# A change to a kernel

A Trainium2 kernel in raw Bass. Each change is traced through the code before it is run; then its result is given, and at the end why.

## The inputs

From the reference program:

~~~python
D_MODEL = 1024
BATCH = 1
SEQ = 1024
DEPTH = 1
DEC_BATCH = 8
DEC_SEQ = 16
PAST_LEN = 256
CHUNK = 64
EPS = 1e-6
NEG_INF = -1e30
N_HEADS_A = 8
N_KV_A = 2
GROUP_A = N_HEADS_A // N_KV_A
HEAD_DIM_A = 64
WINDOW = 128
WIN_CHUNKS = WINDOW // CHUNK
BAND = (WIN_CHUNKS + 1) * CHUNK
N_HEADS_B = 4
DK_B = 128
DV_B = 256
Q_A = N_HEADS_A * HEAD_DIM_A
KV_A = N_KV_A * HEAD_DIM_A
Q_B = N_HEADS_B * DK_B
V_B = N_HEADS_B * DV_B
D_IN = Q_A + 2 * KV_A + 2 * Q_B + 2 * V_B + 2 * D_MODEL
SPLITS = (Q_A,
          Q_A + KV_A,
          Q_A + 2 * KV_A,
          Q_A + 2 * KV_A + Q_B,
          Q_A + 2 * KV_A + 2 * Q_B,
          Q_A + 2 * KV_A + 2 * Q_B + V_B,
          Q_A + 2 * KV_A + 2 * Q_B + 2 * V_B)
N_KEYS = 128
N_EXPERTS = N_KEYS * N_KEYS
PEER_HEADS = 8
PEER_QDIM = 256
PEER_HALF = PEER_QDIM // 2
PEER_TOPK = 16
PEER_BLOCK = 128
kernel_name = 'streaming_swa_retention_peer_step'
_drawn_inputs = setup_inputs
def setup_inputs(seed: int = 0) -> dict:
    key = jax.random.key(seed)
    ks = jax.random.split(key, 20)
    f32 = jnp.float32
    def nrm(k, shape, scale):
        return jax.random.normal(k, shape, f32) * scale
    return {
        'x_prompt': nrm(ks[0], (BATCH, SEQ, D_MODEL), 1.0),
        'x_sample': nrm(ks[1], (DEC_BATCH, DEC_SEQ, D_MODEL), 1.0),
        'cache_swa_k': nrm(ks[2], (DEPTH, DEC_BATCH, WINDOW, N_KV_A, HEAD_DIM_A), 1.0),
        'cache_swa_v': nrm(ks[3], (DEPTH, DEC_BATCH, WINDOW, N_KV_A, HEAD_DIM_A), 1.0),
        'state_ret': nrm(ks[4], (DEPTH, DEC_BATCH, N_HEADS_B, DK_B, DV_B), 0.5),
        'norm_mix': 1.0 + nrm(ks[5], (DEPTH, D_MODEL), 0.01),
        'w_in': nrm(ks[6], (DEPTH, D_MODEL, D_IN), D_MODEL ** -0.5),
        'b_gate': nrm(ks[7], (DEPTH, 2 * D_MODEL), 0.02),
        'attn_sinks': nrm(ks[8], (DEPTH, N_HEADS_A), 0.5),
        'w_branch_a': nrm(ks[9], (DEPTH, Q_A, D_MODEL), Q_A ** -0.5),
        'w_branch_b': nrm(ks[10], (DEPTH, V_B, D_MODEL), V_B ** -0.5),
        'w_out': nrm(ks[11], (DEPTH, D_MODEL, D_MODEL), D_MODEL ** -0.5),
        'norm_ffn': 1.0 + nrm(ks[12], (DEPTH, D_MODEL), 0.01),
        'peer_w_q': nrm(ks[13], (DEPTH, D_MODEL, PEER_HEADS * PEER_QDIM), D_MODEL ** -0.5),
        'peer_sub_k1': nrm(ks[14], (DEPTH, N_KEYS, PEER_HALF), PEER_HALF ** -0.5),
        'peer_sub_k2': nrm(ks[15], (DEPTH, N_KEYS, PEER_HALF), PEER_HALF ** -0.5),
        'peer_u': nrm(ks[16], (DEPTH, N_EXPERTS, D_MODEL), D_MODEL ** -0.5),
        'peer_v': nrm(ks[17], (DEPTH, N_EXPERTS, D_MODEL), PEER_HEADS ** -0.5),
        'norm_final': 1.0 + nrm(ks[18], (D_MODEL,), 0.01),
    }
def setup_inputs(seed=0):
    import zlib
    import numpy as np
    out = dict(_drawn_inputs(seed))
    spreads = {}
    factors = {'norm_mix': 3.317,
     'b_gate': 5.9,
     'attn_sinks': 33.064,
     'norm_ffn': 12.088,
     'norm_final': 33.398}
    for name, (base, spread) in spreads.items():
        noise = np.random.default_rng([zlib.crc32(name.encode()), seed]).standard_normal(out[name].shape)
        drawn = base * np.exp(spread * noise) if base else spread * noise
        out[name] = jnp.asarray(drawn.astype(out[name].dtype))
    for name, factor in factors.items():
        out[name] = (out[name] * factor).astype(out[name].dtype)
    return out
~~~

## The kernel

This version passes the check below. Parts that the changes do not touch are left out, as marked.

~~~python
import math
from contextlib import ExitStack
import concourse.bass as bass
import numpy as np
from concourse import mybir
P = 128
D = 1024
KT = D // P
SEQ, DEC_B, DEC_S = 1024, 8, 16
NB = 1 + SEQ // P
CHUNK, WINDOW, EPS, NEG = 64, 128, 1e-6, -1e30
HA, KV, GRP, HD = 8, 2, 4, 64
HB, DK, DV = 4, 128, 256
QA, KA, VA, QB, KB, VB, RG, GA, GB, D_IN = (0, 512, 640, 768, 1280, 1792, 2816, 3840, 4864, 5888)
WT = 16
WC = D_IN // WT
NKEY, PH, TOPK = 128, 8, 16
# ... lines 18 to 24 stand in the diff
f32 = mybir.dt.float32
u32 = mybir.dt.uint32
ALU = mybir.AluOpType
ACT = mybir.ActivationFunctionType
AX = mybir.AxisListType
def shape_tables():
# ... lines 31 to 36 left out
    row = np.arange(P)
    ks = np.arange(WINDOW + DEC_S)[None, :]
    alibi_s = -slopes[row // DEC_S][:, None] * np.abs(WINDOW + (row % DEC_S)[:, None] - ks)
# ... lines 40 to 55 left out
class Steps:
    def __init__(self, eng, sem, base=0):
        self.eng, self.sem, self.base, self.n = eng, sem, base, 0
    def did(self, ins):
        ins.then_inc(self.sem, 1)
        self.n += 1
    def settle(self):
        self.eng.wait_ge(self.sem, self.base + self.n)
DVE_B = 2
# ... lines 65 to 67 left out
STEPS_B = STEPS_C + 2 * DVE_C
STEPS_P = STEPS_B + (NB - 2) * DVE_B
def trunk_kernel(nc, t, o):
    V, S, G, T = nc.vector, nc.scalar, nc.gpsimd, nc.tensor
    ctx = ExitStack()
    with ctx:
        def sb(stack, name, shape, dt=f32):
            return stack.enter_context(nc.sbuf_tensor(name, shape, dt))
        def sem(name):
            return ctx.enter_context(nc.semaphore(name))
        def dram(name, shape, dt=f32):
            return nc.dram_tensor(name, shape, dt, kind="Internal").ap()
        z_d = dram("z_d", (NB * P, D_IN))
        x1_d = dram("x1_d", (NB * P, D))
        h2_d = dram("h2_d", (NB * P, D))
# ... lines 83 to 88 stand in the diff
        def bank(b, n=1):
            return ps[:, b:b + n, :].rearrange("p b n -> p (b n)")
        def rows(ap, blk):
            return ap[bass.ds(blk * P, P), :] if not isinstance(blk, int) else ap[blk * P:(blk + 1) * P, :]
        s_xt, s_x, s_g, s_kv = sem("s_xt"), sem("s_x"), sem("s_g"), sem("s_kv")
        s_w = [sem(f"s_w{i}") for i in range(2)]
        s_ssq, s_ms, s_sq, s_rstd, s_xg = sem("s_ssq"), sem("s_ms"), sem("s_sq"), sem("s_rstd"), sem("s_xg")
        s_mm, s_zact = sem("s_mm"), sem("s_zact")
        s_zst = [sem(f"s_zst{i}") for i in range(2)]
        s_pool, s_z1 = sem("s_pool"), sem("s_z1")
# ... lines 99 to 103 left out
        with ExitStack() as a:
# ... lines 105 to 108 left out
            ssq = sb(a, "ssq", [P, NB])
            junk = sb(a, "junk", [P, 2, D])
            with nc.Block() as block:
                @block.sync
                def _(sp):
# ... lines 114 to 123 left out
                    for q in range(4):
                        sp.wait_ge(s_zact, 2 * (WT // 4) * (q + 1))
                        cols = slice(q * (WT // 4) * WC, (q + 1) * (WT // 4) * WC)
# ... lines 127 to 129 left out
                def _(act):
# ... lines 131 to 138 left out
                    for n in range(WT):
                        for b in range(2):
                            m = 2 * n + b
                            act.wait_ge(s_mm, m + 1)
                            S.activation((Z1 if b else Z)[:, n * WC:(n + 1) * WC], ps[:, m % AB, 0:WC], ACT.Copy, scale=rstd[:, b:b + 1]).then_inc(s_zact, 1)
                @block.vector
                def _(v):
# ... lines 146 to 150 left out
                    V.tensor_scalar(ssq[:], ssq[:], 1.0 / D, EPS, ALU.mult, ALU.add).then_inc(s_ms, 1)
# ... lines 152 to 154 left out
                def _(pe):
                    pe.wait_ge(s_xg, KT)
                    for n in range(WT):
# ... lines 158 to 168 left out
        names = ("z1 z1b zq z2 xld t1 qkv scores sm_s sm_m sm_mx sm_neg sm_d es exp den rden prob pt ptc oat "
                 "oatc st atm ro rok kvp stn stats var rs rstd yn silu ysil yt ytc ga gates ya mixa "
                 "mixb mix mixt mixtc wo x1 ssq2 ms2 sq2 r2 h2 x1st h2st keep kdec").split()
        s = {n: sem("b_" + n) for n in names}
        s_bw, s_bt, s_cache, s_stl, s_sto = sem("b_weights"), sem("b_tables"), sem("b_cache"), sem("b_state_in"), sem("b_state_out")
        s_copy, s_samp, s_wb, s_fin = sem("b_cache_copy"), sem("b_sample_tables"), sem("b_wb_wo"), sem("b_final_rows")
        s_zero, s_qm, s_kdm, s_sread, s_supd, s_smm = sem("b_zero"), sem("b_qm"), sem("b_kdm"), sem("b_sread"), sem("b_supd"), sem("b_smm")
# ... lines 176 to 184 stand in the diff
                ("Pr", [HA, 2 * P]),
                ("PT", [HA, 2, P]),
# ... lines 187 to 189 left out
        with first as b_:
# ... lines 191 to 212 left out
            def load_mixers(sp, blk, half):
                sp.dma_start(mixers[half], rows(z_d[:, 0:RG], blk)).then_inc(s["z1b" if half else "z1"], 16)
# ... lines 215 to 340 left out
                V.tensor_tensor(X[:], X[:], bank(6, 2), ALU.add).then_inc(s["x1"], 1)
# ... lines 342 to 348 left out
            with nc.Block() as block:
# ... lines 350 to 454 left out
                def _(v):
# ... lines 456 to 464 left out
                    diag = bass.AP(tensor=qm[:].tensor, offset=qm[:].offset,
# ... lines 466 to 553 left out
        def dve_block(v, blk, half, merge):
# ... lines 555 to 560 left out
            q.then_inc(s["kdec"], 1)
            step.did(V.tensor_copy(va[:, 1], z(VA, P, half)))
            v.wait_ge(s["t1"], blk + 1)
# ... lines 564 to 570 stand in the diff
            V.scalar_tensor_tensor(Pr[:, :, 0:P], sc[:, :, 0:P], HD ** -0.5, alibi_c[:] if blk == 1 else alibi[:, :, 0:P], ALU.mult, ALU.add).then_inc(s["sm_s"], 1)
            v.wait_ge(s["st"], blk + 1)
# ... lines 573 to 594 stand in the diff
            for h in range(HB):
                q = V.scalar_tensor_tensor(st[:, h, :], st[:, h, :], math.exp(P * LOG_DECAY[h]),
                                           ps[:, 4 + h // 2, (h % 2) * DV:(h % 2 + 1) * DV], ALU.mult, ALU.add)
# ... lines 598 to 602 left out
        def z(lo, n, half=0):
            if lo < VB:
                return zqk[:, lo:lo + n]
            return zv[:, half, lo - VB:lo - VB + n] if lo < RG else gates[:, lo - RG:lo - RG + n]
        def load_keys_part(sp, blk):
            sp.dma_start(zqk[:], rows(z_d[:, 0:VB], blk)).then_inc(s["zq"], 16)
        def load_values_part(sp, blk):
            sp.dma_start(zv[:, blk % 2], rows(z_d[:, VB:RG], blk)).then_inc(s[HALF[blk % 2]], 16)
# ... lines 611 to 613 left out
        def load_gates(sp, blk):
            sp.dma_start(gates[:], rows(z_d[:, RG:], blk)).then_inc(s["z2"], 16)
# ... lines 616 to 641 left out
        IXD1 = sb(mid, "IXD1", [P, NK], u32)
        GD1 = sb(mid, "GD1", [P, NK])
        with ExitStack() as b_:
# ... lines 645 to 648 left out
            def dve_point(v, blk, j):
                pass
            with nc.Block() as block:
# ... lines 652 to 663 left out
                def _(g):
                    g.wait_ge(s_wb, 16 * 5)
                    g.sem_inc(s_pool, 1)
# ... lines 667 to 684 left out
                def _(v):
# ... lines 686 to 691 left out
                    dve_gate(v, 1)
                    dve_merge(v, 1)
                    dve_residual(v, 1)
# ... lines 695 to 705 stand in the diff
                ("VV", [16, TOPK], f32), ("II", [16, TOPK], u32), ("IF", [16, TOPK], f32), ("CA", [PH, TOPK * TOPK], f32),
                ("BV", [PH, TOPK], f32), ("BP", [PH, TOPK], u32), ("AU", [2, NK], u32), ("AF", [2, NK], f32),
                ("I12", [2, NK], f32), ("IX", [NK], u32), ("GT", [PH, TOPK], f32), ("GS", [PH], f32), ("IXD", [NK], u32),
                ("GD", [NK], f32), ("DOT", [NK], f32), ("GE", [NK], f32), ("WG", [NK], f32), ("nf", [D], f32), ("m4", [4], f32))]
        def load_search(sp):
            sp.dma_start(kt[:, 0], t["sub_k1t"]).then_inc(s_cw, 16)
            sp.dma_start(kt[:, 1], t["sub_k2t"]).then_inc(s_cw, 16)
            sp.dma_start(io[:], t["iota16"]).then_inc(s_cw, 16)
            for k in range(KT):
                sp.dma_start(wq[:, k], t["peer_w_q"][k * P:(k + 1) * P, :]).then_inc(s_cw, 16)
# ... lines 716 to 739 left out
        def act_keys_second(act, blk):
# ... lines 741 to 746 left out
            S.activation((SC1 if blk else SC)[:].rearrange("p k n -> p (k n)"), bank(4, 4), ACT.Copy).then_inc(c["v1"], 1)
# ... lines 748 to 750 left out
        def act_gelu(act, blk, grp):
            act.wait_ge(d["act"], PH * blk + grp + 1)
            cols = slice(grp * UG, (grp + 1) * UG)
            S.activation(GE[:, cols], DOT[:, cols], ACT.Gelu_apprx_tanh).then_inc(d["gelu"], 1)
        def act_norm(act, blk):
            act.wait_ge(d["y"], blk + 1)
# ... lines 757 to 767 stand in the diff
                if (kind, n % UG) == ("u", 0) and grp == PH - 1:
                    g.wait_ge(d["ixl"], blk + 1)
# ... lines 770 to 776 stand in the diff
        def dve_maxima(vals, src, lo, n, step):
            for i in range(n):
                q = V.max(vals[:, i, lo:lo + 8], src[:, i, :])
            step.did(q)
        def dve_places(pos, vals, src, lo, n):
            for i in range(n):
                q = V.max_index(pos[:, i, lo:lo + 8], vals[:, i, lo:lo + 8], src[:, i, :])
# ... lines 784 to 789 left out
        def dve_keys(part, v, blk, step):
# ... lines 791 to 794 left out
            elif part == 5:
                v.wait_ge(c["scc"], blk + 2)
# ... lines 797 to 845 left out
            elif part == 19:
                v.wait_ge(c["ge"], blk + 1)
                V.tensor_reduce(GS[:], GT[:], op=ALU.add, axis=AX.X).then_inc(c["gsum"], 1)
# ... lines 849 to 851 left out
                V.tensor_tensor(GT[:], GT[:], GS[:].unsqueeze(2).to_broadcast([P, PH, TOPK]), ALU.mult).then_inc(c["gate"], 1)
        def dve_hand_over(v, blk):
            v.wait_ge(c["gate"], blk + 1)
            V.tensor_copy((GD1 if blk else GD)[:], GT[:].rearrange("p h k -> p (h k)")).then_inc(d["gtc"], 1)
        def dve_hand_over_places(v, blk):
            v.wait_ge(c["idx"], blk + 1)
            V.tensor_copy(IXD[:, 0:NK - UG], IX[:, 0:NK - UG]).then_inc(d["ixd"], 1)
        def dve_hand_over_last_places(v):
            V.tensor_copy(IXD[:, NK - UG:], IX[:, NK - UG:]).then_inc(d["ixl"], 1)
        FIRST_PART = 7
        def dve_experts(v, blk, more):
            if more:
                step = Steps(v, s_vstep, STEPS_C + DVE_C * (blk + 1))
            v.wait_ge(s_h2, 16)
            v.wait_ge(d["gtc"], blk + 2)
            for n in range(2 * NK):
                kind, grp = ORDER[n // UG]
                k = grp * UG + n % UG
                if more and n % (UG // 2) == 0:
                    part = n // (UG // 2) - FIRST_PART
                    if 0 <= part < PARTS:
                        dve_keys(part, v, blk + 1, step)
                if kind == "v" and n % UG == 0:
                    cols = slice(grp * UG, (grp + 1) * UG)
                    v.wait_ge(d["gelu"], PH * blk + grp + 1)
                    V.tensor_tensor(WG[:, cols], GE[:, cols], GD[:, cols], ALU.mult).then_inc(d["wgt"], 1)
                    v.wait_ge(d["wgt"], PH * blk + grp + 1)
                    if more and grp == PH - 1:
# ... lines 880 to 886 stand in the diff
                    V.tensor_tensor_reduce(out=row, in0=row, in1=H2[:], scale=1.0, scalar=0.0, op0=ALU.mult,
                                           op1=ALU.add, accum_out=DOT[:, k:k + 1]).then_inc(d["freed"], 1)
                    if n % UG == UG - 1:
                        v.wait_ge(d["freed"], 2 * NK * blk + RING + n + 1)
                        v.sem_inc(d["act"], 1)
                elif k < 2:
                    V.tensor_scalar(ACC[:, k], row, WG[:, k:k + 1], None, ALU.mult).then_inc(d["freed"], 1)
                else:
                    v.wait_ge(d["freed"], 2 * NK * blk + RING + n - 1)
                    V.scalar_tensor_tensor(ACC[:, k % 2], row, WG[:, k:k + 1], ACC[:, k % 2], ALU.mult, ALU.add).then_inc(d["freed"], 1)
            v.wait_ge(d["freed"], 2 * NK * blk + RING + 2 * NK)
            V.tensor_tensor(ACC[:, 0], ACC[:, 0], ACC[:, 1], ALU.add).then_inc(d["accz"], 1)
# ... lines 899 to 910 stand in the diff
                wq = sb(q_, "wq_s", [P, KT, PH * 256])
                Q = sb(q_, "Q_s", [P, 16, P])
                qT = sb(q_, "qT_s", [P, 16, P])
            ring = sb(m, "ring_s", [P, RING, D])
            ACC = sb(m, "ACC_s", [P, 2, D])
# ... lines 916 to 929 stand in the diff
                    sp.dma_start(H[:], rows(h2_d, 0)).then_inc(c["hld"], 16)
                    load_search(sp)
# ... lines 932 to 935 left out
                    sp.dma_start(nf[:], t["norm_final"].to_broadcast([P, D])).then_inc(d["nf"], 16)
                    sp.wait_ge(c["ht"], 1)
                    sp.dma_start(H[:], rows(h2_d, 1)).then_inc(c["hld"], 16)
                    sp.wait_ge(c["v1"], 3)
# ... lines 940 to 948 stand in the diff
                @block.tensor
                def _(pe):
                    pe.wait_ge(s_cw, 16 * (KT + 3))
# ... lines 952 to 955 left out
                    for tile in range(WT):
                        pe.wait_ge(s_w[tile % 2], 16 * (WT // 4) + 16 * (tile // 2) + 16)
                        for b in range(PB):
                            n = tile * PB + b
                            pe.wait_ge(s_zact, 2 * WT + n + 1)
# ... lines 961 to 965 left out
                def _(act):
                    act.sem_inc(c["v1"], 1)
                    act.sem_inc(s_zact, AB)
# ... lines 969 to 971 left out
                    for n in range(WT * PB):
                        if n == GATES_AT:
                            act_gates(act, 0)
                        if n == GATES1_AT:
# ... lines 976 to 981 stand in the diff
                        act.wait_ge(s_mm, 2 * WT + n + 1)
                        S.activation(zo[:, tile % 2, b, :], ps[:, n % AB, 0:WC], ACT.Copy, scale=rstd[:, b + 2:b + 3]).then_inc(s_zact, 1)
# ... lines 984 to 989 stand in the diff
                @block.vector
                def _(v):
                    v.sem_inc(c["scc"], 1)
                    v.sem_inc(d["gtc"], 1)
                    v.sem_inc(d["freed"], RING)
# ... lines 995 to 997 left out
                    v.wait_ge(s_cw, 16 * (KT + 3))
                    v.wait_ge(d["nf"], 16)
# ... lines 1000 to 1002 left out
                    assert step.n == DVE_C, step.n
                    dve_hand_over(v, 0)
# ... lines 1005 to 1010 stand in the diff
                    g.sem_inc(d["pool"], 1)
# ... lines 1012 to 1024 stand in the diff
            PT, HO = over(Pr, yT)
            ru = sb(b_, "ru", [P, PG, D])
            rv = sb(b_, "rv", [P, PG, D])
            AC1 = sb(b_, "AC1", [P, D])
# ... lines 1029 to 1039 stand in the diff
                    v.wait_ge(s_ring[8 + k % PG], BASE_R + 16 * (k // PG + 1))
# ... lines 1041 to 1063 stand in the diff
                S.activation(GE1[:, set_columns(i)], DOT1[:, set_columns(i)], ACT.Gelu_apprx_tanh).then_inc(d["gelu"], 1)
            def pool_values(g, grp):
                if grp:
                    g.wait_ge(d["accz"], BASE_V + grp * PG)
# ... lines 1068 to 1082 stand in the diff
                    load_keys_part(sp, 2)
# ... lines 1084 to 1089 stand in the diff
                    for src, dst in ((KA, o["kp"]), (VA, o["vp"])):
                        sp.dma_start(dst, z_d[(NB - 1) * P:, src:src + P]).then_inc(s_copy, 16)
                    for blk in range(2, NB):
# ... lines 1093 to 1098 left out
                        if blk > 2:
                            sp.wait_ge(s["mixt"], blk)
                            load_gates(sp, blk)
                            sp.wait_ge(s["x1"], blk)
                            sp.dma_start(rows(x1_d, blk - 1), X[:]).then_inc(s["x1st"], 16)
                            sp.wait_ge(s["h2"], blk)
                            sp.dma_start(rows(h2_d, blk - 1), HO[:]).then_inc(s["h2st"], 16)
                            sp.wait_ge(s["x1st"], 16 * blk)
# ... lines 1107 to 1113 stand in the diff
                    sp.dma_start(rows(x1_d, NB - 1), X[:]).then_inc(s["x1st"], 16)
                    sp.wait_ge(s["h2"], NB)
                    sp.dma_start(rows(h2_d, NB - 1), HO[:]).then_inc(s["h2st"], 16)
                    sp.wait_ge(d["yo"], 2)
                    sp.dma_start(rows(o["y"], 1), ru[:, 2]).then_inc(d["yst"], 16)
                    sp.wait_ge(s["x1st"], 16 * NB)
                    sp.wait_ge(s["h2st"], 16 * NB)
                    sp.wait_ge(d["yst"], 16 * 2)
                    sp.wait_ge(s_sto, 16 * HB + 16)
                    sp.wait_ge(s_copy, 16 * 6)
# ... lines 1124 to 1137 stand in the diff
                    pe_block(pe, 2, 0, False)
                    pe.wait_ge(s_wb, 16 * 8)
                    for blk in range(3, NB):
# ... lines 1141 to 1146 left out
                def _(act):
# ... lines 1148 to 1156 left out
                    S.activation(ru[:, 2], AC1[:], ACT.Square, accum_out=m41[:, 0:1]).then_inc(d["ssq"], 1)
                    act.wait_ge(d["ms"], 2)
                    S.activation(m41[:, 2:3], m41[:, 1:2], ACT.Sqrt).then_inc(d["sq"], 1)
# ... lines 1160 to 1177 stand in the diff
                    V.tensor_scalar(m41[:, 1:2], m41[:, 0:1], 1.0 / D, EPS, ALU.mult, ALU.add).then_inc(d["ms"], 1)
                    v.wait_ge(d["sq"], 2)
                    V.reciprocal(m41[:, 3:4], m41[:, 2:3]).then_inc(d["r"], 1)
                    v.wait_ge(d["r"], 2)
                    v.wait_ge(d["nf"], 32)
                    V.scalar_tensor_tensor(ru[:, 2], AC1[:], m41[:, 3:4], ru[:, 1], ALU.mult, ALU.mult).then_inc(d["yo"], 1)
        mid.close()
        RS = 8
        GK = 2
        GR, DR = 8, 4
        e = {n: c[n] for n in "hld ht htc q qc qt qtc sc v1 scc hcp".split()}
        e |= {n: d[n] for n in "gelu gtc ixd ixl y ssq ms sq r yo yst x1 nf".split()}
# ... lines 1190 to 1198 stand in the diff
        with ExitStack() as m:
            kt, io, H, hT, SC, VV, II, IF, CA, BV, BP, AU, AF, I12, IX, GT, GS, IXD, GD, DOT, GE, WG, nf, m4 = search_buffers(m, "_p")
            wq = sb(m, "wq", [P, KT, PH * 256])
            Q = sb(m, "Q", [P, 16, P])
            qT = sb(m, "qT", [P, 16, P])
            ring = sb(m, "ring", [P, RS, 2 * D])
# ... lines 1205 to 1208 left out
            gdi = sb(m, "gdi", [P, GR, P])
# ... lines 1210 to 1282 left out
            def act_diagonals(act, blk, g):
                cols = slice(g * GK, (g + 1) * GK)
# ... lines 1285 to 1398 left out
                V.tensor_copy(IXD[:, 0:NK - UG], IX[:, 0:NK - UG]).then_inc(e["ixd"], 1)
            def dve_hand_last(v, blk):
                V.tensor_copy(IXD[:, NK - UG:], IX[:, NK - UG:]).then_inc(e["ixl"], 1)
# ... lines 1402 to 1404 left out
                V.tensor_copy(GD[:], GT[:].rearrange("p h k -> p (h k)")).then_inc(e["gtc"], 1)
# ... lines 1406 to 1411 left out
                V.tensor_scalar(m4[:, 1:2], m4[:, 0:1], 1.0 / D, EPS, ALU.mult, ALU.add).then_inc(e["ms"], 1)
# ... lines 1413 to 1416 left out
                V.scalar_tensor_tensor(X1[:], ACC[:], m4[:, 3:4], nf[:], ALU.mult, ALU.mult).then_inc(e["yo"], 1)
            def dve_values(v, blk, before, more):
                if more is not None:
                    step = Steps(v, s_vstep, BEFORE["step"] + DVE_P * (more - 1))
                v.wait_ge(e["hcp"], BEFORE["hcp"] + blk)
                for k in range(NK):
                    row = ring[:, k % RS, 0:D]
# ... lines 1424 to 1443 left out
            with nc.Block() as block:
# ... lines 1445 to 1487 left out
                def _(act):
# ... lines 1489 to 1492 left out
                    with act.Fori(FB + 1, NB - 2) as blk:
# ... lines 1494 to 1499 left out
                def _(v):
                    v.sem_inc(e["diag"], GR)
                    v.wait_ge(s_cw, 32 * (KT + 3))
                    v.wait_ge(e["nf"], BEFORE["nf"] + 16)
                    step = Steps(v, s_vstep, STEPS_P)
# ... lines 1505 to 1510 left out
                    with v.Fori(FB + 1, NB - 2) as blk:
# ... lines 1512 to 1514 left out
                    dve_sum(v, NB - 1)
                    dve_mean(v, NB - 1)
                    dve_out(v, NB - 1)
                @block.gpsimd
                def _(g):
                    g.wait_ge(s_uv, 32 * (NEXP // P))
                    g.sem_inc(d["pool"], 1)
                    with g.Fori(FB, NB) as blk:
                        g.wait_ge(e["ixd"], BEFORE["ixd"] + blk)
                        g.sem_inc(d["pool"], 1)
                        for n in range(NK):
                            if n % GK == 0:
                                g.wait_ge(e["free"], BEFORE["free"] + NK * (blk - 1) + n + GK - RS)
                                g.sem_inc(d["pool"], 1)
                            if n == NK - UG:
                                g.wait_ge(e["ixl"], BEFORE["ixl"] + blk)
                                g.sem_inc(d["pool"], 1)
                            g.indirect_dma_start(ring[:, n % RS, :], None, uv_d,
                                                 bass.IndirectOffsetOnAxis(ap=IXD[:, n:n + 1], axis=0)).then_inc(s_ring[n % RS], 16)
def kernel(**inputs):
# ... lines 1535 to 1542 left out
    a = {
        "x": x, "x_t": x.T,
        "w_in": w_in.reshape(KT, P, WT, WC).transpose(2, 1, 0, 3).reshape(WT * P, KT * WC),
# ... lines 1546 to 1571 left out
~~~

## The check

Each version is built for the chip and then run in the instruction-level simulator with its race detector on. The run must end, and the outputs must be finite and agree with the reference within bounds. A version can fail by a data race, a semaphore race, a deadlock, NaN or inf, wrong values, a read of memory that it has not written, or a refusal by the build. The simulator fills memory that was never written with NaN and refuses most reads of bytes that still belong to an earlier tile.

## Change 1, to the kernel above

~~~diff
--- before.py
+++ after.py
@@ -18,7 +18,8 @@
 NEXP = NKEY * NKEY
 NK = PH * TOPK
 EARLY = 1
-TABLE_BS, TABLE_E, TABLE_CS = 44, 88, 128
+TABLE_BS, TABLE_E, TABLE_S, TABLE_CS = 22, 40, 60, 72
+AHEAD = 48
 RING = 16
 LOW = -3.0e38
 LOG_DECAY = [math.log1p(-(2.0 ** (-5.0 - h))) for h in range(HB)]
@@ -83,6 +84,7 @@
         idx_d = dram("idx_d", (NB * P, NK), u32)
         gate_d = dram("gate_d", (NB * P, NK))
         uv_d = dram("uv_d", (NEXP, 2 * D))
+        ac_d = dram("ac_d", (P, D))
         ps = ctx.enter_context(nc.psum_tensor("ps", [P, 8, 512], f32))
         ident = sb(ctx, "ident", [P, P])
         s_const = sem("s_const")
@@ -176,9 +178,12 @@
         s_vstep, s_qbd, s_tab = sem("b_dve_step"), sem("b_qbd"), sem("b_prompt_tables")
         s_uv = sem("b_uv_table")
         def pool_table(g, lo, hi):
-            with g.Fori(lo, hi) as part:
-                g.dma_start(uv_d[bass.ds(part * P, P), 0:D], rows(t["peer_u"], part)).then_inc(s_uv, 16)
-                g.dma_start(uv_d[bass.ds(part * P, P), D:], rows(t["peer_v"], part)).then_inc(s_uv, 16)
+            for part in range(lo, hi):
+                if part >= 2:
+                    g.wait_ge(s_uv, 32 * (part - 1))
+                    g.sem_inc(s_pool, 1)
+                g.dma_start(uv_d[part * P:(part + 1) * P, 0:D], rows(t["peer_u"], part)).then_inc(s_uv, 16)
+                g.dma_start(uv_d[part * P:(part + 1) * P, D:], rows(t["peer_v"], part)).then_inc(s_uv, 16)
         def block_buffers(b_, tag):
             return [sb(b_, n + tag, [P] + shape) for n, shape in (
                 ("X", [D]),
@@ -564,7 +569,6 @@
             V.tensor_tensor(qdT[:].rearrange("p h n -> p (h n)"), bank(1), into[:].rearrange("p h n -> p (h n)"), ALU.mult)
             V.tensor_copy(qbT[:].rearrange("p h n -> p (h n)"), bank(1))
             V.tensor_copy(kaT[:, 1], ps[:, 3, 0:P]).then_inc(s["qkv"], 1)
-            dve_point(v, blk, 0)
             v.wait_ge(s["scores"], blk + 1)
             sc = ps[:, 0:4, :].rearrange("p b (h n) -> p (b h) n", h=2)
             V.scalar_tensor_tensor(Pr[:, :, P:], sc[:, :, P:], HD ** -0.5, alibi[:, :, P:], ALU.mult, ALU.add)
@@ -573,22 +577,19 @@
             V.tensor_tensor(atm[:].rearrange("p h n -> p (h n)"), bank(6), intra[:].rearrange("p h n -> p (h n)"), ALU.mult).then_inc(s["atm"], 1)
             dve_softmax(v, blk, 2 * P, sink[:], step)
             dve_probs(v, blk, 2 * P)
+            dve_point(v, blk, 0)
             dve_point(v, blk, 1)
-            dve_point(v, blk, 2)
             if merge:
                 dve_merge(v, blk - 1)
             v.wait_ge(s["pt"], blk + 1)
             V.tensor_copy(PT[:, 4:8].rearrange("p h c n -> p (h c n)"), bank(2, 2)).then_inc(s["ptc"], 1)
-            dve_point(v, blk, 3)
+            dve_point(v, blk, 2)
             v.wait_ge(s["oat"], blk + 1)
             V.tensor_copy(oaT[:].rearrange("p j n -> p (j n)"), bank(0)).then_inc(s["oatc"], 1)
             V.tensor_copy(kaT[:, 0], kaT[:, 1])
             V.tensor_copy(va[:, 0], va[:, 1]).then_inc(s["keep"], 1)
             dve_retention_norm(v, blk, 2, step)
-            dve_point(v, blk, 4)
-            dve_point(v, blk, 5)
-            if blk == NB - 1:
-                dve_point(v, blk, 6)
+            dve_point(v, blk, 3)
             if merge:
                 dve_residual(v, blk - 1)
             v.wait_ge(s["kvp"], blk)
@@ -695,11 +696,12 @@
                     dve_norm2(v, 1)
         c = {n: sem("c_" + n) for n in "hld ht hcp htc q qc qt qtc sc scc v1 cand b2 ab abf idxf idx gd ge gsum gr gate".split()}
         d = {n: sem("d_" + n) for n in "x1 nf freed gelu act wgt accz y ssq ms sq r yo yst ixl ixd pool gtc".split()}
-        s_cw, s_cgate, s_h2 = sem("c_weights"), sem("c_carry"), sem("c_h2")
+        s_cw, s_cgate, s_h2, s_ac = sem("c_weights"), sem("c_carry"), sem("c_h2"), sem("c_ahead")
         s_ring = [sem(f"d_ring{i}") for i in range(RING)]
         UG = NK // PH
         ORDER = [("u", 0)] + [x for g in range(1, PH) for x in (("u", g), ("v", g - 1))] + [("v", PH - 1)]
-        USES = 2 * NK // RING
+        ORDER1 = [("u", 0), ("u", 1), ("v", 0), ("u", 2), ("v", 1), ("v", 2)]
+        USES, USES1 = 2 * NK // RING, 2 * AHEAD // RING
         def search_buffers(stack, tag):
             return [sb(stack, n + tag, [P] + shape, dt) for n, shape, dt in (
                 ("kt", [2, NKEY], f32), ("io", [TOPK], f32), ("H", [D], f32), ("hT", [KT, P], f32), ("SC", [16, NKEY], f32),
@@ -757,11 +759,11 @@
             S.activation(ACC[:, 1], ACC[:, 0], ACT.Square, accum_out=m4[:, 0:1]).then_inc(d["ssq"], 1)
             act.wait_ge(d["ms"], blk + 1)
             S.activation(m4[:, 2:3], m4[:, 1:2], ACT.Sqrt).then_inc(d["sq"], 1)
-        def pool_gathers(g, blk):
+        def pool_gathers(g, blk, order, index):
             g.wait_ge(d["ixd"], blk + 1)
             g.sem_inc(d["pool"], 1)
-            for n in range(2 * NK):
-                kind, grp = ORDER[n // UG]
+            for n in range(len(order) * UG):
+                kind, grp = order[n // UG]
                 if n % 4 == 0:
                     g.wait_ge(d["freed"], 2 * NK * blk + n + 4)
                     g.sem_inc(d["pool"], 1)
@@ -770,7 +772,7 @@
                     g.sem_inc(d["pool"], 1)
                 k = grp * UG + n % UG
                 gather = g.indirect_dma_start(ring[:, n % RING, :], None, t["peer_u"] if kind == "u" else t["peer_v"],
-                                              bass.IndirectOffsetOnAxis(ap=IXD[:, k:k + 1], axis=0))
+                                              bass.IndirectOffsetOnAxis(ap=index[:, k:k + 1], axis=0))
                 gather.then_inc(s_ring[n % RING], 16)
         def carry(v):
             v.sem_inc(s_cgate, 1)
@@ -880,7 +882,7 @@
                         dve_hand_over(v, blk + 1)
                 if more and n == 2 * NK - UG // 2:
                     v.wait_ge(c["idx"], blk + 2)
-                    V.tensor_copy(IXD1[:], IX[:])
+                    V.tensor_copy(IXD1[:], IX[:]).then_inc(d["ixd"], 1)
                 row = ring[:, n % RING, :]
                 v.wait_ge(s_ring[n % RING], USES * 16 * blk + 16 * (n // RING + 1))
                 if kind == "u":
@@ -899,12 +901,38 @@
             v.wait_ge(d["accz"], blk + 1)
             v.wait_ge(d["x1"], 16 * blk + 16)
             V.tensor_tensor(ACC[:, 0], ACC[:, 0], X1[:], ALU.add).then_inc(d["y"], 1)
+        def dve_norm(v, blk):
             v.wait_ge(d["ssq"], blk + 1)
             V.tensor_scalar(m4[:, 1:2], m4[:, 0:1], 1.0 / D, EPS, ALU.mult, ALU.add).then_inc(d["ms"], 1)
             v.wait_ge(d["sq"], blk + 1)
             V.reciprocal(m4[:, 3:4], m4[:, 2:3]).then_inc(d["r"], 1)
             v.wait_ge(d["r"], blk + 1)
             V.scalar_tensor_tensor(X1[:], ACC[:, 0], m4[:, 3:4], nf[:], ALU.mult, ALU.mult).then_inc(d["yo"], 1)
+        def dve_experts_ahead(v):
+            v.wait_ge(s_h2, 32)
+            v.wait_ge(d["gtc"], 3)
+            base = 2 * NK + RING
+            for n in range(2 * AHEAD):
+                kind, grp = ORDER1[n // UG]
+                k = grp * UG + n % UG
+                if kind == "v" and n % UG == 0:
+                    cols = slice(grp * UG, (grp + 1) * UG)
+                    v.wait_ge(d["gelu"], PH + grp + 1)
+                    V.tensor_tensor(WG[:, cols], GE[:, cols], GD1[:, cols], ALU.mult).then_inc(d["wgt"], 1)
+                    v.wait_ge(d["wgt"], PH + grp + 1)
+                row = ring[:, n % RING, :]
+                v.wait_ge(s_ring[n % RING], USES * 16 + 16 * (n // RING + 1))
+                if kind == "u":
+                    V.tensor_tensor_reduce(out=row, in0=row, in1=H2A, scale=1.0, scalar=0.0, op0=ALU.mult,
+                                           op1=ALU.add, accum_out=DOT[:, k:k + 1]).then_inc(d["freed"], 1)
+                    if n % UG == UG - 1:
+                        v.wait_ge(d["freed"], base + n + 1)
+                        v.sem_inc(d["act"], 1)
+                elif k == 0:
+                    V.tensor_scalar(ACCA, row, WG[:, k:k + 1], None, ALU.mult).then_inc(d["freed"], 1)
+                else:
+                    v.wait_ge(d["freed"], base + n)
+                    V.scalar_tensor_tensor(ACCA, row, WG[:, k:k + 1], ACCA, ALU.mult, ALU.add).then_inc(d["freed"], 1)
         with ExitStack() as m:
             kt, io, H, hT, SC, VV, II, IF, CA, BV, BP, AU, AF, I12, IX, GT, GS, IXD, GD, DOT, GE, WG, nf, m4 = search_buffers(m, "_s")
             with ExitStack() as q_:
@@ -916,14 +944,15 @@
             X1 = sb(m, "X1_s", [P, D])
             H2 = sb(m, "H2_s", [P, D])
             SC1 = sb(m, "SC1_s", [P, 16, NKEY])
+            H2A, ACCA = [SC1[:, 8 * i:8 * i + 8, :].rearrange("p k n -> p (k n)") for i in range(2)]
             PB = NB - 2
             xg = sb(m, "xg", [P, KT, PB * P])
             w = sb(m, "w", [P, 2, KT, WC])
             zo = sb(m, "zo", [P, 2, PB, WC])
             z_t = z_d[2 * P:, :].rearrange("(b p) c -> p b c", p=P)
-            GATES_AT, GATES1_AT = 12, 70
+            GATES_AT, GATES1_AT = 4, 56
             def gelu_at(n):
-                return (n - 16) // 12 if 16 <= n < 16 + 12 * PH and (n - 16) % 12 == 0 else None
+                return (n - 11) // 11 if 11 <= n < 11 + 11 * PH and (n - 11) % 11 == 0 else None
             with nc.Block() as block:
                 @block.sync
                 def _(sp):
@@ -940,9 +969,15 @@
                     sp.dma_start(H2[:], rows(h2_d, 0)).then_inc(s_h2, 16)
                     sp.dma_start(X1[:], rows(x1_d, 0)).then_inc(d["x1"], 16)
                     for tile in range(2, WT):
+                        if tile == WT - 2:
+                            sp.wait_ge(c["scc"], 3)
+                            sp.dma_start(H2A, rows(h2_d, 1)).then_inc(s_h2, 16)
                         sp.wait_ge(s_mm, 2 * WT + PB * (tile - 1))
                         sp.dma_start(w[:, tile % 2].rearrange("p k c -> p (k c)"),
                                      t["w_in"][tile * P:(tile + 1) * P, :]).then_inc(s_w[tile % 2], 16)
+                    sp.wait_ge(d["freed"], RING + 2 * NK + 2 * AHEAD)
+                    sp.dma_start(ac_d, ACCA).then_inc(s_ac, 16)
+                    sp.wait_ge(s_ac, 16)
                     sp.wait_ge(d["yo"], 1)
                     sp.dma_start(rows(o["y"], 0), X1[:]).then_inc(d["yst"], 16)
                     sp.wait_ge(d["yst"], 16)
@@ -976,6 +1011,8 @@
                             act_gates(act, 1)
                         if gelu_at(n) is not None:
                             act_gelu(act, 0, gelu_at(n))
+                        if n in (96, 104):
+                            act_gelu(act, 1, (n - 96) // 8)
                         tile, b = n // PB, n % PB
                         if b == 0 and tile >= 2:
                             act.wait_ge(s_zst[tile % 2], 16 * (tile // 2))
@@ -984,6 +1021,7 @@
                         if b == PB - 1:
                             act.wait_ge(s_zact, 2 * WT + AB + n + 1)
                             act.dma_start(z_t[:, :, tile * WC:(tile + 1) * WC], zo[:, tile % 2]).then_inc(s_zst[tile % 2], 16)
+                    act_gelu(act, 1, 2)
                     act_norm(act, 0)
                     for p in range(2):
                         act.wait_ge(s_zst[p], 16 * (WT // 2))
@@ -1005,6 +1043,8 @@
                     dve_hand_over_places(v, 0)
                     dve_hand_over_last_places(v)
                     dve_experts(v, 0, True)
+                    dve_experts_ahead(v)
+                    dve_norm(v, 0)
                 @block.gpsimd
                 def _(g):
                     g.wait_ge(s_cw, 16 * (KT + 3))
@@ -1012,13 +1052,16 @@
                     for p in range(2):
                         g.wait_ge(s_w[p], 16 * (WT // 4) + 16)
                         g.sem_inc(d["pool"], 1)
-                    pool_table(g, TABLE_E, TABLE_CS)
+                    pool_table(g, TABLE_E, TABLE_S)
                     g.wait_ge(c["v1"], 3)
                     g.sem_inc(d["pool"], 1)
-                    pool_gathers(g, 0)
-        PG = 3
-        SET = 6 * PG
-        SETS = NK // SET
+                    pool_gathers(g, 0, ORDER, IXD)
+                    pool_gathers(g, 1, ORDER1, IXD1)
+                    pool_table(g, TABLE_S, TABLE_CS)
+        PG, PTS = 3, 4
+        SET = PTS * PG
+        SETS = (NK - AHEAD) // SET + 1
+        REST = NK - AHEAD
         with ExitStack() as b_:
             (zqk, zv, gates, X, Pr, qbT, kbT, atm, oaT, yn, yT, bg, gf, wa, wb, wo, qaT, qdT, alibi, intra, into,
              outd, kdec, sink, mx, ngm, es, rs, stats, mv, sdv, sm2) = prompt_buffers(b_, "_p")
@@ -1029,11 +1072,11 @@
             H21 = sb(b_, "H21", [P, D])
             DOT1, GE1, WG1 = [sb(b_, n, [P, NK]) for n in ("DOT1", "GE1", "WG1")]
             m41 = sb(b_, "m41", [P, 4])
-            BASE_U, BASE_V, BASE_G, BASE_W, BASE_R = RING + 2 * NK, 1, PH, PH, 16 * USES
+            BASE_U, BASE_V, BASE_G, BASE_W, BASE_R = RING + 2 * NK + 2 * AHEAD, 1, PH + 3, PH + 3, 16 * (USES + USES1)
             def places(grp):
-                return range(grp * PG, min(grp * PG + PG, NK))
+                return range(grp * PG, min(grp * PG + PG, REST))
             def set_columns(i):
-                return slice(i * SET, NK if i == SETS - 1 else (i + 1) * SET)
+                return slice(i * SET, min((i + 1) * SET, REST))
             def dve_expert_dots(v, grp):
                 for k in places(grp):
                     row = ru[:, k % PG, :]
@@ -1041,23 +1084,23 @@
                     V.tensor_tensor_reduce(out=row, in0=row, in1=H21[:], scale=1.0, scalar=0.0, op0=ALU.mult,
                                            op1=ALU.add, accum_out=DOT1[:, k:k + 1]).then_inc(d["freed"], 1)
             def dve_expert_values(v, grp):
-                if grp % 6 == 0 and grp // 6 < SETS:
-                    cols = set_columns(grp // 6)
-                    v.wait_ge(d["gelu"], BASE_G + grp // 6 + 1)
-                    V.tensor_tensor(WG1[:, cols], GE1[:, cols], GD1[:, cols], ALU.mult).then_inc(d["wgt"], 1)
-                    v.wait_ge(d["wgt"], BASE_W + grp // 6 + 1)
+                if grp % PTS == 0:
+                    cols = set_columns(grp // PTS)
+                    v.wait_ge(d["gelu"], BASE_G + grp // PTS + 1)
+                    V.tensor_tensor(WG1[:, cols], GE1[:, cols], GD1[:, AHEAD + cols.start:AHEAD + cols.stop], ALU.mult).then_inc(d["wgt"], 1)
+                    v.wait_ge(d["wgt"], BASE_W + grp // PTS + 1)
                 for k in places(grp):
                     row = rv[:, k % PG, :]
                     v.wait_ge(s_ring[11 + k % PG], BASE_R + 16 * (k // PG + 1))
                     if k == 0:
-                        V.tensor_scalar(AC1[:], row, WG1[:, k:k + 1], None, ALU.mult).then_inc(d["accz"], 1)
+                        v.wait_ge(s_ac, 32)
                     else:
                         v.wait_ge(d["accz"], BASE_V + k)
-                        V.scalar_tensor_tensor(AC1[:], row, WG1[:, k:k + 1], AC1[:], ALU.mult, ALU.add).then_inc(d["accz"], 1)
+                    V.scalar_tensor_tensor(AC1[:], row, WG1[:, k:k + 1], AC1[:], ALU.mult, ALU.add).then_inc(d["accz"], 1)
             def dve_point(v, blk, j):
-                grp = 6 * (blk - 2) + j
-                if blk > 2 and j < 6:
-                    dve_expert_values(v, grp - 6)
+                grp = PTS * (blk - 2) + j
+                if blk > 2:
+                    dve_expert_values(v, grp - PTS)
                 dve_expert_dots(v, grp)
             def act_set(act, i):
                 act.wait_ge(d["freed"], BASE_U + set_columns(i).stop)
@@ -1068,15 +1111,16 @@
                     g.sem_inc(d["pool"], 1)
                 for k in places(grp):
                     g.indirect_dma_start(rv[:, k % PG, :], None, t["peer_v"],
-                                         bass.IndirectOffsetOnAxis(ap=IXD1[:, k:k + 1], axis=0)).then_inc(s_ring[11 + k % PG], 16)
+                                         bass.IndirectOffsetOnAxis(ap=IXD1[:, AHEAD + k:AHEAD + k + 1], axis=0)).then_inc(s_ring[11 + k % PG], 16)
             def pool_dots(g, grp):
-                if grp:
+                if grp and grp * PG < REST:
                     g.wait_ge(d["freed"], BASE_U + grp * PG)
                     g.sem_inc(d["pool"], 1)
                 for k in places(grp):
                     g.indirect_dma_start(ru[:, k % PG, :], None, t["peer_u"],
-                                         bass.IndirectOffsetOnAxis(ap=IXD1[:, k:k + 1], axis=0)).then_inc(s_ring[8 + k % PG], 16)
-            LAST = 6 * SETS
+                                         bass.IndirectOffsetOnAxis(ap=IXD1[:, AHEAD + k:AHEAD + k + 1], axis=0)).then_inc(s_ring[8 + k % PG], 16)
+            LAST = PTS * (SETS - 1)
+            TAIL = -(-REST // PG)
             with nc.Block() as block:
                 @block.sync
                 def _(sp):
@@ -1084,6 +1128,7 @@
                     load_values_part(sp, 2)
                     load_tables(sp)
                     sp.dma_start(H21[:], rows(h2_d, 1)).then_inc(s_h2, 16)
+                    sp.dma_start(AC1[:], ac_d).then_inc(s_ac, 16)
                     load_gates(sp, 2)
                     load_rows(sp, 2)
                     load_branches(sp)
@@ -1107,7 +1152,7 @@
                             load_rows(sp, blk)
                     sp.wait_ge(s["stn"], NB)
                     sp.dma_start(o["sp"].rearrange("(h p) v -> p h v", p=DK), st[:]).then_inc(s_sto, 16)
-                    sp.wait_ge(d["freed"], BASE_U + NK)
+                    sp.wait_ge(d["freed"], BASE_U + REST)
                     sp.dma_start(ru[:, 0], rows(x1_d, 1)).then_inc(d["x1"], 16)
                     sp.dma_start(ru[:, 1], t["norm_final"].to_broadcast([P, D])).then_inc(d["nf"], 16)
                     sp.wait_ge(s["x1"], NB)
@@ -1124,14 +1169,13 @@
                 @block.gpsimd
                 def _(g):
                     for blk in range(2, NB):
-                        for j in range(7 if blk == NB - 1 else 6):
-                            grp = 6 * (blk - 2) + j
-                            if blk > 2 and j < 6:
-                                pool_values(g, grp - 6)
+                        for j in range(PTS):
+                            grp = PTS * (blk - 2) + j
+                            if blk > 2:
+                                pool_values(g, grp - PTS)
                             pool_dots(g, grp)
-                            if TABLE_CS + grp < NEXP // P:
-                                pool_table(g, TABLE_CS + grp, TABLE_CS + grp + 1)
-                    for grp in range(LAST - 6, LAST + 1):
+                            pool_table(g, TABLE_CS + 2 * grp, TABLE_CS + 2 * grp + 2)
+                    for grp in range(LAST, TAIL):
                         pool_values(g, grp)
                 @block.tensor
                 def _(pe):
@@ -1160,18 +1204,17 @@
                 @block.vector
                 def _(v):
                     v.wait_ge(s_tab, 16 * 14)
-                    v.wait_ge(s_h2, 32)
+                    v.wait_ge(s_h2, 48)
                     for blk in range(2, NB):
                         dve_block(v, blk, blk % 2, blk > 2)
                     dve_gate(v, NB - 1)
-                    for grp in range(LAST - 6, LAST - 3):
+                    for grp in range(LAST, TAIL - 1):
                         dve_expert_values(v, grp)
                     dve_merge(v, NB - 1)
-                    for grp in range(LAST - 3, LAST + 1):
-                        dve_expert_values(v, grp)
+                    dve_expert_values(v, TAIL - 1)
                     dve_residual(v, NB - 1)
                     dve_norm2(v, NB - 1)
-                    v.wait_ge(d["accz"], BASE_V + NK)
+                    v.wait_ge(d["accz"], BASE_V + REST)
                     v.wait_ge(d["x1"], 32)
                     V.tensor_tensor(AC1[:], AC1[:], ru[:, 0], ALU.add).then_inc(d["y"], 1)
                     v.wait_ge(d["ssq"], 2)
@@ -1190,9 +1233,9 @@
         e |= {"dot": d["act"], "gdi": d["wgt"], "diag": d["accz"], "free": d["freed"], "h3": sem("e_h3")}
         FB = 1 + EARLY
         BEFORE = {"hld": 16, "ht": 1, "htc": 1, "q": 6, "qc": 2, "qt": 0, "qtc": 2, "sc": 0, "v1": 1, "scc": 2, "hcp": -1,
-                  "gelu": PH + SETS - NK // GK, "gtc": 2, "ixd": 0, "ixl": 0, "y": 1, "ssq": 1, "ms": 1, "sq": 1, "r": 1, "yo": 1,
-                  "yst": 16, "x1": 16, "nf": 32, "dot": PH - NK, "gdi": PH + SETS - NK, "diag": 1 + GR, "free": RING + 2 * NK,
-                  "h3": -16, "ring": 16 * USES - 16 * (NK // RS), "step": STEPS_P - 20}
+                  "gelu": BASE_G + SETS - NK // GK, "gtc": 2, "ixd": 1, "ixl": 0, "y": 1, "ssq": 1, "ms": 1, "sq": 1, "r": 1, "yo": 1,
+                  "yst": 16, "x1": 16, "nf": 32, "dot": PH + 3 - NK, "gdi": BASE_W + SETS - NK, "diag": BASE_V + REST + GR - NK,
+                  "free": BASE_U + REST - NK, "h3": -16, "ring": BASE_R - 16 * (NK // RS), "step": STEPS_P - 20}
         KEYS_H, KEYS_Q, KEYS_T, KEYS_S = 0, 12, 48, 68
         HALVES = 25
         DVE_P = 20
~~~

### Trace

1. The hunks, in order.
- Table bounds become 22/40/60/72, and `AHEAD = 48` is new.
- `ac_d` is new DRAM of (P, D).
- `pool_table` is unrolled, with a wait on `s_uv`.
- `dve_block` has four points, the first after `dve_probs`.
- `s_ac`, `ORDER1` and `USES1` are new.
- `pool_gathers` takes an order and an index tile.
- The `IXD1` copy increments `d["ixd"]`.
- `dve_norm` is split off, and `dve_experts_ahead` is new.
- `H2A` and `ACCA` are the two halves of `SC1`.
- The gate and gelu positions move.
- sp loads `H2A` and stores `ACCA`. ACT gains three gelus. Pool gains a second gather run.
- The prompt phase does 80 places in groups of 3 and sets of 12, with `AC1` loaded from `ac_d`.
- The `BEFORE` constants follow.

2. Table coverage. The printed calls give 40..60, 60..72, and then `TABLE_CS + 2 * grp` for grp 0..27 (7 blocks of 4), so 72..128. The calls for 0..40 are left out. If they use the named bounds 22 and 40, the total is 32*128, which `g.wait_ge(s_uv, 32 * (NEXP // P))` needs. Each part writes its own rows of `uv_d`.

3. The throttle: `g.wait_ge(s_uv, 32 * (part - 1))`. At part 2, DMAs for parts 0 and 1 are out, 64 in all, and the wait is for 32. Can different increments meet it? Yes: no wait orders part 1's increments behind part 0's, and the Trainium skill's DMA page says that two DMAs in flight on one semaphore can fill each other's count. Does any reader rely on that value? No: after it come only writes to fresh rows. The sole reader of `uv_d` waits for the full 4096. So no bytes depend on it. Whether the detector objects to such a counting wait on one issuing queue is not shown. The residue stays open as a semaphore-race risk.

4. Second gather run. `d["ixd"]` is 1 after `dve_hand_over_places`, 2 after the `IXD1` copy at n=248. `pool_gathers(g, 1, ...)` waits for 2. At n=0 it waits freed >= 260. Slots 0..3 were last used by n=240..243 of block 0, whose releases bring freed to 16+244 = 260: exact. n=92 waits 352; slots 12..15 were used at global 332..335, released at 352. `grp == PH - 1` never holds in `ORDER1`, so no `ixl` wait arises.

5. `dve_experts_ahead` counts. The ring wait is 256 + 16*(n//16+1), first 272, last 352 at n=95; this agrees with 16 uses plus 6. base = 272. At n=15 it waits 288 and increments `d["act"]` to 9. v0 at n=32 waits gelu 9, v1 at n=64 waits 10, v2 at n=80 waits 11. `wgt` goes 8 to 11. The value chain waits `base + n`, which is op n-1 complete, so the read of `ACCA` after its write is ordered. `GD1` is guarded by gtc >= 3 (1 initial, two hand-overs). GE and DOT columns reused for block 1 had their earlier readers closed by the block 0 gelu and wgt waits.

6. `SC1` aliasing. The DMA into `H2A` waits `c["scc"] >= 3`. The initial 1 plus one per block gives 3 after block 1's keys, and part 5 itself waits `blk + 2` = 3. The instruction carrying that increment is left out; its use as a release of the score tile fits the initial `v.sem_inc(c["scc"], 1)`. `ACCA` is first written by DVE at ahead n=32, past that wait. Each half is 8*128 = 1024 columns, matching D. The new semaphore value 32 cannot be mixed with the first 16, since DVE waits `s_h2 >= 16` before part 0 of block 1.

7. Is there a deadlock between sp, ACT and DVE? Part 4 of block 1 runs at n = 8*11 = 88, which needs gelu 0 and 1, at ACT n=11 and 22. So sp's scc wait at tile 14 can be met without ACT beyond 22. ACT at n=96 waits act >= 9, which needs DVE through block 0, hence gelus up to the eighth at n=88 (already issued), and the `H2A` load, which needs scc. Tile 13 weights are issued before the sp wait, so PE can feed n up to 97. It closes.

8. Gate position. `act_gates(act, 1)` now stands at 56 with gelus at 11, 22, 33, 44, 55 before it: five. In the earlier form the position 70 had gelus at 16, 28, 40, 52, 64: also five. DVE needs the sixth at v5, n=192; part 17 is called at n=192 ahead of that gelu wait. The producer of the gate input is left out, but the relative order is unchanged. `GATES_AT` 4 precedes gelu 0 at 11, as 12 preceded 16.

9. Norm of block 0. `act_norm` follows `act_gelu(act, 1, 2)`, which waits act 11, given before v1 of the ahead loop. DVE reaches `dve_norm` only after v2, which needs gelu 11, issued before `act_norm`. No cycle. The sp store waits freed 16+256+96 = 368, the final value, then `s_ac` 16, then `yo`. `ACC` and `X1` are untouched by the ahead loop.

10. Prompt phase. REST = 80, SETS = 80//12+1 = 7, the last set being 72..80. TAIL = 27 and LAST = 24. Block 2 does groups 0..3 (k 0..11); block 8 does 24..27, with 24..26 covering 72..79 and 27 empty. `pool_dots(27)` skips its wait because 81 < 80 is false. Values lag by 4: block 8 ends at group 23, then 24, 25 and 26 follow. `act_set(i)` waits BASE_U + 12(i+1), or +80 at the end. Its call site is left out, but seven sets for seven blocks matches the earlier count. Pool and DVE both take values before dots in each point, so neither outruns the other.

11. `AC1`. The load raises `s_ac` to 32 after sp's own wait of 16, and k=0 waits 32. Then `accz` runs 1 to 81, and the final wait is BASE_V + 80. Weights use `GD1[:, 48 + ...]` and indices use `IXD1[:, 48 + k]`, up to 127. `s_h2` reaches 48 with `H21`, as waited. `ru[:, 0]` is overwritten after freed BASE_U + 80.

12. Carried constants.
- free: BASE_U + 80 - 128.
- diag: 1 + 80 + 8 - 128.
- gelu: 11 + 7 - 64.
- gdi: 11 + 7 - 128.
- dot: 11 - 128.
- ring: 352 - 256.
- ixd: 1, for a total of 2 and a first wait of 3.

Each equals the real total less one block, the form of the older values. No SBUF tile was added.

13. Weighing. Data order, counts and cycles close on the printed lines. The riskiest new access is the DMA into the `SC1` half, closed by `sp.wait_ge(c["scc"], 3)`. The only open place is the counting throttle on `s_uv`, which different completions can meet though no data hangs on it. If anything fails first, it is a semaphore race there. The forecast leans to a pass.

Verdict before the run: it passes the check (chance of passing: 62 in 100).

### Result

The version failed with a semaphore race.

~~~text
SemaphoreRace: Pool (I-543) waits for semaphore $192 b_uv_table >= 32, which can be met by Pool (I-538) (incremented it to 16), Pool (I-539) (incremented it to 32) and also by Pool (I-540) (incremented it to 48), Pool (I-541) (incremented it to 64): on hardware the wait may pass after either.
~~~

## Trying a fix

Step 3 found it: at part 2, `g.wait_ge(s_uv, 32 * (part - 1))` asks for 32 on `b_uv_table`. Part 0's I-538 and I-539 can supply it, and so can part 1's I-540 and I-541. Each throttle wait must count every copy issued.

~~~diff
--- before.py
+++ after.py
@@ -180,6 +180,6 @@
         def pool_table(g, lo, hi):
             for part in range(lo, hi):
-                if part >= 2:
-                    g.wait_ge(s_uv, 32 * (part - 1))
+                if part >= 2 and part % 2 == 0:
+                    g.wait_ge(s_uv, 32 * part)
                     g.sem_inc(s_pool, 1)
                 g.dma_start(uv_d[part * P:(part + 1) * P, 0:D], rows(t["peer_u"], part)).then_inc(s_uv, 16)
~~~

At each even part, `32 * part` equals all increments issued so far, and later ones follow the wait. All table bounds are even, so at most two parts stay in flight as before. Pool waits only for its own earlier copies, so no cycle appears, and the final 4096 is unchanged. The left-out table calls likely use the named bounds. A fault hidden behind this early one, in the aliasing or the carried counts, is the main risk. Chance of passing: 77 in 100.

The patched version passed the check.

The pass confirms that the counting wait was the fault and that none hid behind it in this check; the patched version was not run on a chip. The patch cures it but adds order: part 2 now also waits for part 1, so the overlap between pairs is lost. "as before" is loose, since the old wait could let a third part start with neither of two complete. That `32 * part` equals all increments issued so far rests on the left-out table calls, whose bounds and order the try guessed.

## Why change 1 failed

A wait for at least a count is safe against an uncounted increment that can fill that count in a counted one's place only when that increment is ordered after the wait or after the counted ones; the Trainium skill's DMA page says why DMAs in flight are neither. Before the change, `pool_table` itself had no wait between its copies.

On a chip the old wait could pass with neither part complete. No bytes hang on it, so data would likely be unharmed (not run).

The trace in hindsight. Step 3 reached the exact lines and numbers and answered its own question, "Can different increments meet it?", with yes. It then asked whether any reader relies on the value, and left the checker's view as "not shown". That test belongs to a data race. The check as stated fails a version for a semaphore race of itself. Step 3's own answer met that description on every schedule, since no wait separates the first four DMAs.

Step 13 then ranked this certain condition as "the only open place" and forecast a pass. The replaced `Fori` form gave the new line no cover, because the passing kernel's only printed wait on `s_uv` was for the full total.

The counts of steps 4, 5, 7, 8, 10 and 12 hold when recounted, and the patched version passed with all of them unchanged.

To carry over. When a change adds a throttle wait on a semaphore shared by several DMAs in flight, compare the waited value with the total issued on it so far. A smaller value that the waiter does not already know reached is a semaphore race under this check even when no data depends on the wait, unless the issuer of the later DMAs already knows the DMAs it counts complete when it issues them.
